# A change to a kernel

A Trainium2 kernel in raw Bass. Each change is traced through the code before it is run; then its result is given, and at the end why.

## The inputs

From the reference program:

~~~python
D_MODEL = 1024
BATCH = 1
SEQ = 512
DEPTH = 2
GRID_W = 64
CTX_LEN = 256
N_MOD = 9
FFN_DIM = 256 * ((8 * D_MODEL // 3 + 255) // 256)
SSD_P = 64
SSD_HEADS = D_MODEL // SSD_P
SSD_DI = SSD_HEADS * SSD_P
SSD_G = 2
SSD_N = 128
D_CONV = 5
CONV_CH = SSD_DI + 2 * SSD_G * SSD_N
CHUNK = 128
MLA_DN = 128
MLA_DR = 64
MLA_DV = 128
MLA_HEADS = D_MODEL // MLA_DV
MLA_Q_RANK = 3 * D_MODEL // 8
MLA_KV_RANK = D_MODEL // 4
GQA_HD = 64
GQA_HQ = D_MODEL // GQA_HD
GQA_HKV = GQA_HQ // 4
GQA_REP = GQA_HQ // GQA_HKV
WINDOW = 128
QBLK = 128
ROPE_BASE = 10000.0
EPS = 1e-6
N_EVEN = (DEPTH + 1) // 2
N_ODD = DEPTH // 2
_E0 = SSD_DI
_E1 = _E0 + CONV_CH
_E2 = _E1 + 2 * SSD_HEADS
_E3 = _E2 + MLA_Q_RANK
_E4 = _E3 + MLA_KV_RANK
E_SPLITS = [_E0, _E1, _E2, _E3, _E4]
E_IN = _E4 + MLA_DR
MIX_E = SSD_DI + MLA_HEADS * MLA_DV
O_SPLITS = [GQA_HQ * GQA_HD, GQA_HQ * GQA_HD + GQA_HKV * GQA_HD]
O_IN = GQA_HQ * GQA_HD + 2 * GQA_HKV * GQA_HD
F32 = jnp.float32
~~~

The reference program's inputs, by name, type and shape:

~~~text
x: float32 [1, 512, 1024]
c: float32 [1, 1024]
ctx: float32 [1, 256, 1024]
c_ctx: float32 [1024]
w_mod: float32 [2, 1024, 9216]
b_mod: float32 [2, 9216]
w_ff1_in: float32 [2, 1024, 5632]
w_ff1_out: float32 [2, 2816, 1024]
w_ff2_in: float32 [2, 1024, 5632]
w_ff2_out: float32 [2, 2816, 1024]
w_in_e: float32 [1, 1024, 3296]
conv_w: float32 [1, 5, 1536]
conv_b: float32 [1, 1536]
dt_bias: float32 [1, 2, 16]
a_log: float32 [1, 2, 16]
d_skip: float32 [1, 16]
ssd_norm: float32 [1, 1024]
mla_qa_norm: float32 [1, 384]
w_qb: float32 [1, 384, 1536]
mla_kv_norm: float32 [1, 256]
w_kvb: float32 [1, 256, 2048]
mla_qn_norm: float32 [1, 128]
mla_qr_norm: float32 [1, 64]
mla_kn_norm: float32 [1, 128]
mla_kr_norm: float32 [1, 64]
w_out_e: float32 [1, 2048, 1024]
w_in_o: float32 [1, 1024, 1536]
gqa_q_norm: float32 [1, 64]
gqa_k_norm: float32 [1, 64]
sink: float32 [1, 16]
w_out_o: float32 [1, 1024, 1024]
~~~

## The kernel

This version passes the check below. Parts that the changes do not touch are left out, as marked.

~~~python
from contextlib import ExitStack
import numpy as np
import concourse.bass as bass
from concourse import mybir
F32 = mybir.dt.float32
F32R = mybir.dt.float32r
ACT = mybir.ActivationFunctionType
ALU = mybir.AluOpType
AX = mybir.AxisListType.X
P = 128
D = 1024
DB = D // P
SEQ, CTX = 512, 256
T = SEQ + CTX
GRID_W = 64
LN_EXP = "natural_log_exp_and_others"
FFN = 2816
FB = FFN // P
EPS = 1e-6
NT = T // P
SEGS = ((0, SEQ, 0), (SEQ, T, 1))
Z0, XBC0, DT0, QA0, CKV0, KR0 = 0, 1024, 2560, 2592, 2976, 3232
HEADS, SP = 16, 64
MH, DN, DR, DV = 8, 128, 64, 128
QH, KVH, HD = 16, 4, 64
PART = (8, 8, 6)
RING = 4
SLOT = 8 * P
C_ID, C_ONE, C_BLK, C_UF, C_UB, C_TF, C_TB, C_MP, C_MN, C_SW, C_COS, C_SIN = (
    0, 128, 256, 384, 512, 640, 768, 896, 1024, 1152, 1280, 1792)
C_ALL = 2304
NEG = -1.0e30
VA_MOD, VA_C, VA_CC, VA_N = 0, 72, 80, 88
VB_MOD, VB_SSD, VB_QA, VB_KV, VB_QN, VB_KN, VB_QR, VB_KR, VB_GQ, VB_GK, VB_CB, VB_N = (
    0, 72, 80, 83, 85, 86, 87, 88, 89, 90, 91, 103)
VC_N = 60
# ... lines 37 to 87 left out
def build(nc, a, out):
# ... lines 89 to 91 left out
    with ExitStack() as ctx:
        def sb(name, cols):
            return ctx.enter_context(nc.sbuf_tensor(name, [P, cols], F32))
        def sem(name):
            return ctx.enter_context(nc.semaphore(name))
        ps = ctx.enter_context(nc.psum_tensor("ps", [P, 4096], F32))
        def pair(p, n=T):
            return ps[:, 1024 * p:1024 * p + n]
        HALF = T // 2
        def cuts(t):
            return [(c0, c0 + HALF) for c0 in (0, HALF)] if t == T else [(0, t)]
        def ps_at(p, c0, c1):
            b = c0 // HALF
            return ps[:, 1024 * p + 512 * b + c0 - HALF * b:1024 * p + 512 * b + c1 - HALF * b]
        def halves(p):
            return ps[:, 1024 * p:1024 * p + 1024].rearrange("p (b c) -> p b c", b=2)[:, :, 0:HALF]
        def two(x):
            return x.rearrange("p (b c) -> p b c", b=2)
        def bank(b, c0=0, c1=512):
            return ps[:, 512 * b + c0:512 * b + c1]
        h_sb = sb("h_sb", DB * T)
        arena = -(-nc.sbuf_base // 32) * 32
        def at(name, first, cols, dt=F32):
            return nc.alloc_sbuf_tensor_at(name, [P, cols], dt, offset=arena + 4 * first)
        u_sb = at("u_sb", 0, 8 * T)
# ... lines 117 to 121 left out
        m_sum = at("m_sum", 37 * T, 6 * D)
# ... lines 123 to 138 left out
        PADC = T + 8
# ... lines 140 to 147 left out
        WIN = 10 * P
# ... lines 149 to 162 left out
        def blocks_(x, t=T):
            return x[:, :].rearrange("p (b t) -> p b t", t=t)
# ... lines 165 to 176 left out
        def c_(at, n=P):
            return cst[:, at:at + n]
        ident, ones, blk64 = c_(C_ID), c_(C_ONE), c_(C_BLK)
        eps = small[:, 0:1]
        dtb, alog, aexp = small[0:32, 1:2], small[0:32, 2:3], small[0:32, 3:4]
        xin = u_sb[:, :].rearrange("p (n d) -> p n d", d=D)
        xtok = xin
        rows = rows[:, :].rearrange("p (n d) -> p n d", d=P)
        vt = vt[:, :].rearrange("p (n d) -> p n d", d=D)
        gv, btok = (x[:, :].rearrange("p (n d) -> p n d", d=256) for x in (gv, btok))
        btok_all, dtk_all = btok.rearrange("p n d -> p (n d)"), dtk[:, :]
        st = st[:, :].rearrange("p (d k n) -> p d k n", d=2, k=5)
        xdt = xdt[:, :].rearrange("p (b d n) -> p b d n", b=2, d=2)
        xw = xdt[:, 0, :, :]
        rr = rr[:, :].rearrange("p (b d n) -> p b d n", b=2, d=2)
        ee, mf = (x[:, :].rearrange("p (b n) -> p b n", b=2) for x in (ee, mf))
        gg = gg[:, :].rearrange("p (c d n) -> p c d n", c=NT, d=2)
        dtk = dtk[:, :].rearrange("p (k c h) -> p k c h", k=2, c=NT)
        dec = dec[:, :]
        wdt = wdt[:, :].rearrange("p (d c h) -> p d c h", d=2, c=NT)
        dcb = dec[:, 192:384].rearrange("p (c h) -> p c h", c=NT)
        kept = nc.dram_tensor("kept_u", (2, DB, P, T), F32R, kind="Internal").ap()
        const_in, x_in, rows_in = sem("const_in"), sem("x_in"), sem("rows_in")
        w_full = [sem(f"w_full{i}") for i in range(RING)]
        w_used = sem("w_used")
        eps_set = sem("eps_set")
        vec_t, vec_done, sc_done = sem("vec_t"), sem("vec_done"), sem("sc_done")
        xt_done, h_loaded = sem("xt_done"), sem("h_loaded")
        c_in = sem("c_in")
        m_full = [sem("m_full0"), sem("m_full1")]
        m_came = [sem(f"m_came{i}") for i in range(8)]
        m_used, m_mm, mod_raw, mod_done = sem("m_used"), sem("m_mm"), sem("mod_raw"), sem("mod_done")
        n_sq, n_ss, n_ln, n_rs, n_t, n_u = (sem("n_" + s) for s in ("sq", "ss", "ln", "rs", "t", "u"))
        n_lo, n_ac = sem("n_lo"), sem("n_ac")
        u_kept, u_back = sem("u_kept"), sem("u_back")
        hn_hi, hn_lo, at_oh, y_rnd, y_low = sem("hn_hi"), sem("hn_lo"), sem("at_oh"), sem("y_rnd"), sem("y_low")
        w_split_hi, w_split_lo = sem("w_split_hi"), sem("w_split_lo")
        f_silu, f_prod, f_hi, f_lo = sem("f_silu"), sem("f_prod"), sem("f_hi"), sem("f_lo")
        o_res = sem("o_res")
        hn_sq, hn_raw, hn_ss, hn_ln, hn_rs, hn_n, hn_rp, hn_sin, hn_cos, hn_fin = (
            sem("hn_" + s) for s in ("sq", "raw", "ss", "ln", "rs", "n", "rp", "sin", "cos", "fin"))
        v_mm, v_done = sem("v_mm"), sem("v_done")
        at_sc, at_m0, at_nm, at_ex, at_ri, at_pn, at_tr, at_pt, at_pv, at_o = (
            sem("at_" + s) for s in ("sc", "m0", "nm", "ex", "ri", "pn", "tr", "pt", "pv", "o"))
        kk_two, wn_tail = sem("kk_two"), sem("wn_tail")
        wn_sc, wn_mk, wn_mx, wn_m, wn_nm, wn_sk, wn_ex, wn_es, wn_l, wn_ri, wn_n0, wn_n1, wn_tr, wn_pt, wn_pv, wn_hi, wn_lo = (
            sem("wn_" + s) for s in ("sc", "mk", "mx", "m", "nm", "sk", "ex", "es", "l", "ri", "n0", "n1", "tr", "pt", "pv",
                                     "hi", "lo"))
        pj_ev = sem("pj_ev")
        cv_pad, cv_tap, cv_out, pad_zero = sem("cv_pad"), sem("cv_tap"), sem("cv_out"), sem("pad_zero")
        dt_abs, dt_exp, dt_ln, dt_dt, dt_da = (sem("dt_" + s) for s in ("abs", "exp", "ln", "dt", "da"))
        a_exp = sem("a_exp")
        tk_dt, tk_dtc, tk_x, tk_xc, tk_b, tk_bc = (sem("tk_" + s) for s in ("dt", "dtc", "x", "xc", "b", "bc"))
        dc_mm, dc_exp, dc_w = sem("dc_mm"), sem("dc_exp"), sem("dc_w")
        s_xw, s_mm, s_dec, s_st = sem("s_xw"), sem("s_mm"), sem("s_dec"), sem("s_st")
        g_mm, g_done = sem("g_mm"), sem("g_done")
        y_xdt, y_r, y_seg, y_sum, y_in, y_exp, y_e, y_m, y_t, y_s, y_x, y_mm, y_out = (
            sem("y_" + s) for s in ("xdt", "r", "seg", "sum", "in", "exp", "e", "m", "t", "s", "x", "mm", "out"))
        m_z, m_sq, m_ss, m_ln, m_rs, m_y = (sem("m_" + s) for s in ("z", "sq", "ss", "ln", "rs", "y"))
        out_t, out_c, out_st = sem("out_t"), sem("out_c"), sem("out_st")
        rk = lambda w: w.rearrange("(k p) n -> p k n", p=P)
        w_mod = [rk(a["w_mod"][l]) for l in range(2)]
# ... lines 239 to 243 left out
        def slot(s, k, m=P):
            return ring[:, s * SLOT:s * SLOT + k * m].rearrange("p (k m) -> p k m", m=m)
        class Filler:
            def __init__(self, sp):
                self.sp, self.n = sp, 0
            def put(self, parts, i=None, per=0, c=0):
# ... lines 250 to 253 left out
                else:
                    v = i * per + (self.n + c - RING + 1)
                    if not isinstance(v, int) or v > 0:
                        self.sp.wait_ge(w_used, v)
                for dst, src in parts(s):
                    self.sp.dma_start(dst, src).then_inc(w_full[s], 16)
                if i is None:
                    self.n += 1
        def landed(eng, n):
            eng.wait_ge(w_full[n % RING], 16 * LANDED[n])
        def block(w, k0, k, c0, m=P):
            return lambda s: [(slot(s, k, m), w[:, k0:k0 + k, bass.ds(c0, m)])]
        OUT = [(w_oute, 8, 8, T, 1, (o_hi, o_lo)), (w_oute, 0, 8, T, 1, (y_hi, y_lo)), (w_outo, 0, 8, SEQ, 4, (go_hi, go_lo))]
        FF_NORM = [0, 2, 3, 5]
        FF_T = [T, T, T, SEQ]
        PARTS = range(len(PART))
# ... lines 270 to 272 left out
        R_MLA, R_SSD, R_GQA = 0, 1, 2
        R_FF = lambda i_f, part: 3 + len(PART) * i_f + part
        RUN = ([R_FF(0, x) for x in PARTS] + [R_MLA, R_SSD] + [R_FF(1, x) for x in PARTS]
               + [R_FF(2, x) for x in PARTS] + [R_GQA] + [R_FF(3, x) for x in PARTS])
        RES = {r: DB * i for i, r in enumerate(RUN)}
        MODS = {(0, 0): [(0, 2), (1, 1), (1, 0)], (0, 1): [(1, 2), (2, 2)], (0, 2): [(2, 1), (2, 0)],
                (1, 0): [(3, 1), (3, 0), (3, 2)], (1, 1): [(4, 2)], (1, 2): [(4, 1), (4, 0)],
                (2, 0): [(5, 2)], (2, 2): [(5, 1), (5, 0)]}
        NORM_BY = {R_FF(0, 2): 1, R_SSD: 2, R_FF(1, 2): 3, R_FF(2, 2): 4, R_GQA: 5}
        MODS_AT = {1: (0, 2), 3: (1, 2), 4: (2, 2)}
        SEAM_BANK = {1: 4, 3: 2, 4: 4}
        JOBS = [(0, 1), (0, 0)] + [x for key in sorted(MODS) for x in MODS[key]]
        JOB = {x: i for i, x in enumerate(JOBS)}
        PIECES, n_first = {}, 16
        n_piece = n_first
        for key in sorted(MODS):
# ... lines 289 to 293 left out
        def sync_out(f, r):
            w, k0, nk = OUT[r][:3]
            with f.sp.Fori(1, DB // RING + 1) as i:
                for dd in range(-RING, 0):
                    f.put(block(w, k0, nk, i * (RING * P) + dd * P), i, RING, dd)
            f.n += DB
        BASE = {}
        n_ = 0
        def ff_names(i_f):
            return [x for part in PARTS for x in (("ffi", i_f, part), ("out", R_FF(i_f, part)))]
# ... lines 304 to 321 left out
        LANDED = []
        for i in range(n_):
            LANDED.append(transfers[i] + (LANDED[i - RING] if i >= RING else 0))
        FH = {(i_f, part): FB * i_f + sum(PART[:part]) for i_f in range(4) for part in PARTS}
        WIDE = [SLOT] * n_
# ... lines 327 to 333 left out
        def act_split(act, n):
            landed(act, n)
            if n > 1:
                act.wait_ge(w_used, n - 1)
            act.copy(w_hi[:, (n % 2) * SLOT:(n % 2) * SLOT + WIDE[n]],
                     ring[:, (n % RING) * SLOT:(n % RING) * SLOT + WIDE[n]]).then_inc(w_split_hi, 1)
        def act_split_in(act, i, c, base):
            n = base + c
            act.wait_ge(w_full[n % RING], i * 16 + 16 * LANDED[n])
            act.wait_ge(w_used, i * RING + (n - 1))
            act.copy(w_hi[:, (n % 2) * SLOT:(n % 2) * SLOT + SLOT],
                     ring[:, (n % RING) * SLOT:(n % RING) * SLOT + SLOT]).then_inc(w_split_hi, 1)
        def dve_split(dve, n, i=0):
            if isinstance(i, int):
                n, i = n + RING * i, 0
            dve.wait_ge(w_split_hi, i * RING + (n + 1))
            b, s = (n % 2) * SLOT, (n % RING) * SLOT
            dve.tensor_tensor(w_lo[:, b:b + WIDE[n]], ring[:, s:s + WIDE[n]], w_hi[:, b:b + WIDE[n]],
                              ALU.subtract).then_inc(w_split_lo, 1)
        def three_products(pe, p, n, k, hi, lo, t, start, stop, whole=False):
            wh, wl = (w[:, (n % 2) * SLOT + P * k:(n % 2) * SLOT + P * k + P] for w in (w_hi, w_lo))
            halved = t == T and not whole
            cs = cuts(t) if halved else [(c0, min(t, c0 + 512)) for c0 in range(0, t, 512)]
            for i, (w, x) in enumerate(((wh, hi), (wh, lo), (wl, hi))):
                for c0, c1 in cs:
                    mm = pe.matmul(ps_at(p, c0, c1) if halved else pair(p)[:, c0:c1], w, x[:, c0:c1],
                                   start=start and i == 0, stop=stop and i == 2)
            return mm
        def read_as(p, x, t):
            return (two(x), halves(p)) if t == T else (x, pair(p, t))
        def mod_group(g):
            return mod[:, 48 * g:48 * g + 48].rearrange("p (q d s) -> p q d s", q=3, d=8)
        def bmod(g):
            v = va if g < 3 else vb
            return v[:, g % 3 * 24:g % 3 * 24 + 24].rearrange("p (q d) -> p q d", q=3)
        NORM_T = [T, T, T, T, T, SEQ]
        NORM_RUN = range(6)
        NEXT = [("ffi", 0, 0), "even", ("ffi", 1, 0), ("ffi", 2, 0), "odd", ("ffi", 3, 0)]
        NORM_AFTER = [None, R_FF(0, 2), R_SSD, R_FF(1, 2), R_FF(2, 2), R_GQA]
        def h_ready(eng, n, d):
            if n == 0:
                eng.wait_ge(h_loaded, d + 1)
            else:
                eng.wait_ge(o_res, RES[NORM_AFTER[n]] + d + 1)
        def act_square(act, n, d):
# ... lines 379 to 383 left out
            else:
                first = 6 * (n - 1)
                if d < 2:
                    act.wait_ge(n_ss, 7 + n)
                    if first:
                        act.wait_ge(n_ac, first)
                else:
                    act.wait_ge(n_ac, first + max(1, d - 2))
            act.activation(sqn[:, d % 2, :t], h[:, d, :t], ACT.Square).then_inc(n_sq, 1)
        def pool_squares(pool, n):
            t = NORM_T[n]
            for d in range(1, DB - 1):
                pool.wait_ge(n_sq, 8 * n + d + 1)
                if d > 1:
                    pool.wait_ge(n_ac, 6 * (n - 1) + d - 1)
                pool.tensor_tensor(acc[:, :t], sqn[:, 0, :t] if d == 1 else acc[:, :t], sqn[:, d % 2, :t],
                                   ALU.add).then_inc(n_ac, 1)
        def act_norm(act, n):
            t = NORM_T[n]
# ... lines 403 to 419 left out
        def act_shift(act, n, run, d):
            t = NORM_T[n]
            act.wait_ge(n_t, 8 * run + d + 1)
            for t0, t1, s in SEGS:
                if t0 < t:
                    x = act.activation(u_hi[:, d, t0:t1], hid_f[:, d % 2, t0:t1], ACT.Identity,
                                       bias=mod_group(n)[:, 0, d, s:s + 1])
            x.then_inc(n_u, 1)
# ... lines 428 to 448 left out
        def dve_norm(dve, n):
# ... lines 450 to 453 left out
            dve.wait_ge(n_rs, n + 1)
            dve.wait_ge(mod_done, max(JOB[n, 0], JOB[n, 1]) + 1)
            for q in range(DB + 1):
                if q < DB:
# ... lines 458 to 461 left out
                if q == 6 and n in MODS_AT:
                    for slot_, job in enumerate(MODS[MODS_AT[n]]):
                        dve_mod(dve, job, slot_, SEAM_BANK[n])
        def dve_scale(dve, n, run, d):
            t = NORM_T[n]
            if d >= 2:
                dve.wait_ge(n_lo, 8 * run + d - 1)
            for t0, t1, s in SEGS:
                if t0 < t:
                    x = dve.scalar_tensor_tensor(out=hid_f[:, d % 2, t0:t1], in0=h[:, d, t0:t1],
                                                 scalar=mod_group(n)[:, 1, d, s:s + 1],
                                                 in1=rsn[:, t0:t1], op0=ALU.mult, op1=ALU.mult)
            x.then_inc(n_t, 1)
        def dve_low(dve, n, run, d):
            t = NORM_T[n]
            dve.wait_ge(n_u, 8 * run + d + 1)
            for t0, t1, s in SEGS:
                if t0 < t:
                    x = dve.scalar_tensor_tensor(out=u_lo[:, d, t0:t1], in0=hid_f[:, d % 2, t0:t1],
                                                 scalar=mod_group(n)[:, 0, d, s:s + 1],
                                                 in1=u_hi[:, d, t0:t1], op0=ALU.add, op1=ALU.subtract)
            x.then_inc(n_lo, 1)
        def mod_src(x, k):
            g, q = x
            return w_mod[g // 3][:, k, (g % 3 * 3 + q) * D:(g % 3 * 3 + q + 1) * D]
        def pool_mod_first(pool):
            for n in range(n_first):
                if n >= 8:
                    pool.wait_ge(m_used, n - 7)
                pool.dma_start(m_first[:, D * (n % 8):D * (n % 8) + D],
                               mod_src(JOBS[n // DB], n % DB)).then_inc(m_came[n % 8], 16)
        def pool_keep(pool):
            for d in range(DB):
                pool.wait_ge(n_lo, 8 * NORM_RUN[1] + d + 1)
                for e, x in enumerate((u_hi, u_lo)):
                    pool.dma_start(kept[e, d], x[:, d, :]).then_inc(u_kept, 16)
        def pool_fetch(pool):
            pool.wait_ge(u_kept, 32 * DB)
            pool.wait_ge(at_o, n_mla)
            for d in range(DB):
                for e, x in enumerate((u_hi, u_lo)):
                    pool.dma_start(x[:, d, :], kept[e, d]).then_inc(u_back, 16)
        def pool_mod(pool, i_f, part):
            if part == 0:
                pool.wait_ge(n_t, 8 * (NORM_RUN[FF_NORM[i_f]] + 1))
            for n, x, k, _ in PIECES[i_f, part]:
                if n >= n_first + 2:
                    pool.wait_ge(m_used, n - 1)
                pool.dma_start(m_in[:, D * (n % 2):D * (n % 2) + D], mod_src(x, k)).then_inc(m_full[n % 2], 16)
        def m_add(dve, w, k, slot_):
            for s in range(2):
                at_, by = m_sum[:, D * (2 * slot_ + s):D * (2 * slot_ + s) + D], sc[:, 2 * k + s:2 * k + s + 1]
                if k:
                    x = dve.scalar_tensor_tensor(out=at_, in0=w, scalar=by, in1=at_, op0=ALU.mult, op1=ALU.add)
                else:
                    x = dve.tensor_scalar(at_, w, by, None, ALU.mult)
            x.then_inc(m_used, 1)
        def dve_mod_first(dve, job):
            for k in range(DB):
                n = DB * job + k
                if n == 0:
                    dve.wait_ge(sc_done, 1)
                if k:
                    dve.wait_ge(m_used, n)
                dve.wait_ge(m_came[n % 8], 16 * (n // 8 + 1))
                m_add(dve, m_first[:, D * (n % 8):D * (n % 8) + D], k, job)
        def dve_mod_piece(dve, n, x, k, slot_, first, jobs):
            if k:
                dve.wait_ge(m_used, n - jobs + 1)
            elif first:
                dve.wait_ge(m_mm, first)
            dve.wait_ge(m_full[n % 2], 16 * ((n - n_first) // 2 + 1))
            m_add(dve, m_in[:, D * (n % 2):D * (n % 2) + D], k, slot_)
        def pe_mod(pe, x, slot_, used, first=4):
            pe.wait_ge(m_used, used)
            q = x[1]
            for d in range(DB):
                for s in range(2):
                    c0 = 16 * q + 2 * d + s
                    mm = pe.matmul(bank(first + slot_, c0, c0 + 1), m_sum[:, D * (2 * slot_ + s) + P * d:D * (2 * slot_ + s) + P * d + P],
                                   ones[:, 0:1], start=True, stop=True)
            mm.then_inc(m_mm, 1)
        def dve_mod(dve, x, slot_, first=4):
            g, q = x
            dve.wait_ge(m_mm, JOB[x] + 1)
            raw = bank(first + slot_, 16 * q, 16 * q + 16).rearrange("p (d s) -> p d s", s=2)
            m = mod_group(g)
            for s in range(2):
                y = dve.scalar_tensor_tensor(out=m[:, q, :, s], in0=raw[:, :, s],
                                             scalar=1.0 if q == 1 else 0.0, in1=bmod(g)[:, q, :],
                                             op0=ALU.add, op1=ALU.add)
            y.then_inc(mod_raw, 1)
            dve.wait_ge(mod_raw, JOB[x] + 1)
            dve.tensor_scalar(m[:, q, :, :], m[:, q, :, :], 0.5 if q == 2 and g % 3 != 1 else 1.0, None,
                              ALU.mult).then_inc(mod_done, 1)
        def sync_ffi(f, i_f, part):
            def body(i):
                for jj in range(2):
                    for up in range(2):
                        col = up * FFN + (sum(PART[:part]) + jj) * P
                        f.put(block(w_ffi[i_f], 0, 8, i * (2 * P) + col), i, 4, 2 * jj + up)
            body(0)
            with f.sp.Fori(1, PART[part] // 2) as i:
                body(i)
            f.n += 2 * PART[part]
        def pe_ffi(pe, i_f, part):
            t, b, m = FF_T[i_f], FH[i_f, part], BASE["ffi", i_f, part]
            if part:
                pe.wait_ge(o_res, RES[R_FF(i_f, part - 1)] + DB - 1)
            def body(i):
                for jj in range(2):
                    if isinstance(i, int) and jj == 0 and part == 0:
                        for k in range(DB + 1):
                            for up in range(2):
                                kk = k - up
                                if k == 0 and up == 0 or k == 1 and up == 1:
                                    v = b - 1
                                    if v > 0:
                                        pe.wait_ge((f_silu, f_prod)[up], v)
# ... lines 581 to 588 left out
                        continue
                    if isinstance(i, int) and jj == 1 and part == 0 and FF_NORM[i_f] in MODS_AT:
                        pe.wait_ge(mod_raw, JOB[MODS[MODS_AT[FF_NORM[i_f]]][-1]] + 1)
                    if part and isinstance(i, int) and jj == 1:
                        pe.wait_ge(o_res, RES[R_FF(i_f, part - 1)] + DB)
                    for up, sem_ in ((0, f_silu), (1, f_prod)):
                        v = b + jj - 1
                        if not isinstance(i, int):
                            pe.wait_ge(sem_, i * 2 + v)
                        elif v > 0:
# ... lines 599 to 607 left out
        def act_ffi(act, i_f, part):
            t, n, b = FF_T[i_f], BASE["ffi", i_f, part], FH[i_f, part]
            def body(i):
                for jj in range(2):
                    for up in range(2):
                        c = 2 * jj + up
                        if not part and isinstance(i, int) and not i and c < 3:
                            continue
                        if isinstance(i, int):
                            act_split(act, n + c)
                        else:
                            act_split_in(act, i, c, n)
                    if not isinstance(i, int) or jj:
                        round_hidden(act, i * 2 + (jj - 1), 1 - jj, i * 2 + (b + jj), t)
                    if not part and isinstance(i, int) and not i and not jj:
# ... lines 623 to 636 left out
        def round_hidden(act, j, q, done, t):
            act.wait_ge(f_prod, done)
            dst = hid_hi[:, j:j + 1, :t] if isinstance(j, int) else hid_hi[:, bass.ds(j, 1), :t]
            act.copy(dst, hid_f[:, q:q + 1, :t]).then_inc(f_hi, 1)
        def mods_used(i_f, part):
            return PIECES[i_f, part][-1][0] + 1
        def dve_prod(dve, q, t):
            if t == T:
                return dve.tensor_tensor(two(hid_f[:, q, :]), two(hid_f[:, q, :]), halves(2 + q), ALU.mult)
            return dve.tensor_tensor(hid_f[:, q, :t], hid_f[:, q, :t], pair(2 + q, t), ALU.mult)
        def dve_ffi(dve, i_f, part):
            pieces = PIECES.get((i_f, part))
            t, n, b = FF_T[i_f], BASE["ffi", i_f, part], FH[i_f, part]
            rounds = PART[part]
            def mods(i, jj, spot):
                if pieces is None:
                    return
                late = 0 if part else 3
                spots, u = 3 * rounds - late, (2 * i + jj) * 3 + spot - late
                jobs = len(MODS[i_f, part])
                for piece in pieces[u * len(pieces) // spots:(u + 1) * len(pieces) // spots] if u >= 0 else []:
                    dve_mod_piece(dve, *piece, JOB[MODS[i_f, part][0]], jobs)
            def body(i):
                for jj in range(2):
# ... lines 661 to 671 left out
                    if part or not isinstance(i, int) or i or jj:
                        dve_split(dve, n + 2 * jj + 1, i)
                    mods(i, jj, 1)
                    if not isinstance(j, int) or j >= 0:
                        dve.wait_ge(f_hi, i * 2 + (b + jj))
                        d = (lambda x: x[:, j:j + 1, :t] if isinstance(j, int) else x[:, bass.ds(j, 1), :t])
                        dve.tensor_tensor(d(hid_lo), hid_f[:, q:q + 1, :t], d(hid_hi), ALU.subtract).then_inc(f_lo, 1)
                    mods(i, jj, 2)
            if pieces is not None:
                for i in range(PART[part] // 2):
                    body(i)
# ... lines 683 to 686 left out
        def act_out(act, r):
            w, k0, nk, t, g, src = OUT[r]
            n = NORM_BY.get(r)
            if n:
                act.preload_act_table_set(LN_EXP)
            for d in range(2 if r < 3 else 0, DB):
                act_split(act, BASE["out", r] + d)
                if r >= 3 and d == 1:
                    round_hidden(act, nk - 1, (nk - 1) % 2, FH[src] + nk, t)
                if n and d >= 2:
                    act_square(act, n, d - 2)
        def dve_out_ff(dve, r):
# ... lines 699 to 701 left out
            for x in range(DB if last else DB + 2):
# ... lines 703 to 708 left out
                if x == 1:
                    dve.wait_ge(f_hi, FH[i_f, part] + nk)
                    dve.tensor_tensor(hid_lo[:, nk - 1, :t], hid_f[:, q, :t], hid_hi[:, nk - 1, :t],
                                      ALU.subtract).then_inc(f_lo, 1)
                jobs = [] if last else MODS.get((i_f, part), [])
                if jobs and x == 2:
                    dve_mod(dve, jobs[0], 0)
                    dve.wait_ge(mod_done, JOB[jobs[0]] + 1)
                if x == DB + 1 and part + 1 < len(PART):
                    dve_split(dve, BASE["ffi", i_f, part + 1])
                if x >= 2:
                    dve_residual(dve, r, x - 2)
                if x == 6:
                    for slot_, job in enumerate(jobs):
                        if slot_:
                            dve_mod(dve, job, slot_)
        def pe_out(pe, r):
            w, k0, nk, t, g, src = OUT[r]
            ff = r >= 3
            if ff:
                pe.wait_ge(f_lo, FH[src] + nk - 1)
            mods = MODS.get(src, []) if ff and r not in NORM_BY else []
            hi, lo = (hid_hi, hid_lo) if ff else src
            for d in range(DB):
                if RES[r] + d > 1:
                    pe.wait_ge(o_res, RES[r] + d - 1)
                n = BASE["out", r] + d
                pe.wait_ge(w_split_lo, n + 1)
                for k in range(nk):
                    if ff and d == 0 and k == nk - 1:
                        pe.wait_ge(f_lo, FH[src] + nk)
                    if r == R_SSD and d == 0:
                        pe.wait_ge(y_low, k + 1)
                    mm = three_products(pe, d % 2, n, k, hi[:, k], lo[:, k], t, k == 0, k == nk - 1)
                mm.then_inc(w_used, 1)
                if d < len(mods):
                    pe_mod(pe, mods[d], d, mods_used(*src))
        def dve_residual(dve, r, d):
            t, g = OUT[r][3:5]
            dve.wait_ge(w_used, BASE["out", r] + d + 1)
            whole = t < T
            for t0, t1, s in SEGS if whole else ((0, HALF, 0), (HALF, SEQ, 0), (SEQ, T, 1)):
                if t0 < t:
                    x = dve.scalar_tensor_tensor(out=h[:, d, t0:t1],
                                                 in0=pair(d % 2)[:, t0:t1] if whole else ps_at(d % 2, t0, t1),
                                                 scalar=mod_group(g)[:, 2, d, s:s + 1],
                                                 in1=h[:, d, t0:t1], op0=ALU.mult, op1=ALU.add)
            x.then_inc(o_res, 1)
        def dve_out(dve, r):
            b = BASE["out", r]
            for d in range(DB):
                if d + 2 < DB:
                    dve_split(dve, b + d + 2)
                dve_residual(dve, r, d)
        GAIN = {"qn": VB_QN, "kn": VB_KN, "qr": VB_QR, "kr": VB_KR, "gq": VB_GQ, "gk": VB_GK}
        WIDTH = {"qa": 384, "ckv": 256, "kr": 64, "qn": 128, "kn": 128, "qr": 64, "gk": 64, "gq": 64}
        DST = {"qa": qa, "ckv": ckv, "qn": qn, "kn": kn, "qr": qr, "gk": gk, "gq": gq}
        def dst_of(it):
            if it["kind"] == "gk":
                return gk[:, 2 * it["i"], :]
            return kr if it["kind"] == "kr" else DST[it["kind"]][:, it["i"], :]
        def gain_of(it):
            k = {"qa": VB_QA + it["i"], "ckv": VB_KV + it["i"]}.get(it["kind"], GAIN.get(it["kind"]))
            return vb[:, k:k + 1]
        def item_chunk(it):
            kind, i = it["kind"], it["i"]
            if kind == "qa":
# ... lines 776 to 791 left out
        def item_in(it):
            return {"qn": (3, qa_hi, qa_lo), "qr": (3, qa_hi, qa_lo),
                    "kn": (2, ckv_hi, ckv_lo)}.get(it["kind"], (8, u_hi, u_lo))
        def sync_items(f, m0, m1):
            for m in range(m0, m1):
                f.put(item_chunk(items[m]))
        def pe_items(pe, m0, m1, norm_n):
            base = BASE["even" if m0 == 0 else "odd"]
            for q in range(m0, m1 + 2):
# ... lines 801 to 826 left out
                if m0 <= m < m1:
                    it = items[m]
                    pe.wait_ge(hn_sq, m + 1)
                    if m == m0:
                        pe.wait_ge(mod_raw, JOB[MODS[MODS_AT[norm_n]][-1]] + 1)
                    if it["start"] and it["norm"] > 0:
                        pe.wait_ge(hn_ln, it["norm"])
# ... lines 834 to 839 left out
                if m0 <= m < m1 and items[m]["rope"]:
                    it = items[m]
                    pe.wait_ge(hn_n, it["norm"] + 1)
                    if it["nrope"] > 0:
                        pe.wait_ge(hn_sin, it["nrope"])
                    pe.matmul(bank(6), c_(C_SW), dst_of(it)[:, 0:SEQ], start=True, stop=True).then_inc(hn_rp, 1)
        def act_items(act, m0, m1, base):
            act.preload_act_table_set(LN_EXP)
            for q in range(m0, m1 + 1):
                if q < m1:
# ... lines 850 to 855 left out
                    dst, src = read_as(q % 2, sqh[:, q % 2, :t], t)
                    act.activation(dst, src, ACT.Square).then_inc(hn_sq, 1)
                    if it["kind"] == "kn" and it["i"] == 0:
                        act.wait_ge(u_kept, 32 * DB)
                    dst, src = read_as(q % 2, dst_of(it)[:, :t], t)
                    act.activation(dst, src, ACT.Identity, scale=gain_of(it)).then_inc(hn_raw, 1)
                m = q - 1
                if m0 <= m and items[m]["stop"]:
# ... lines 864 to 878 left out
        def dve_items(dve, m0, m1):
            base = BASE["even" if m0 == 0 else "odd"]
            for m in range(m0, m1 + 1):
                if m < m1:
                    dve_split(dve, base + m - m0 + 2)
                    if items[m]["stop"]:
                        dve_head_norm(dve, m)
                if m > m0 and items[m - 1]["rope"]:
                    dve_rope(dve, items[m - 1])
# ... lines 888 to 902 left out
        def dve_rope(dve, it):
            nr = it["nrope"]
            d, tmp = dst_of(it)[:, 0:SEQ], rope_t[:, :]
            dve.wait_ge(hn_rp, nr + 1)
            if nr:
                dve.wait_ge(hn_fin, nr)
            dve.tensor_tensor(tmp, cst[:, C_SIN:C_SIN + SEQ], bank(6), ALU.mult).then_inc(hn_sin, 1)
            dve.tensor_tensor(d, d, cst[:, C_COS:C_COS + SEQ], ALU.mult).then_inc(hn_cos, 1)
            dve.wait_ge(hn_sin, nr + 1)
            dve.wait_ge(hn_cos, nr + 1)
            dve.tensor_tensor(d, d, tmp, ALU.add).then_inc(hn_fin, 1)
        def sync_v(f, which):
            for half in range(2):
                if which == "e":
                    src = w_kvb.rearrange("p k (h n) -> p k h n", n=DN + DV)[:, :, 4 * half:4 * half + 4, DN:DN + DV]
                    f.put(lambda s, src=src: [(slot(s, 2, 512)[:, k, :].rearrange("p (h n) -> p h n", n=DV),
                                               src[:, k]) for k in range(2)])
                else:
                    f.put(block(w_ino, 4 * half, 4, (QH + KVH) * HD, 256))
        def v_products(pe, out, xh, xl, n, k, m, start, stop):
            b = (n % 2) * SLOT + m * k
            for i, (x, w) in enumerate(((xh, w_hi), (xl, w_hi), (xh, w_lo))):
                mm = pe.matmul(out, x, w[:, b:b + m], start=start and i == 0, stop=stop and i == 2)
            return mm
# ... lines 927 to 955 left out
        def dve_v_e(dve):
            dve.wait_ge(u_kept, 32 * DB)
            for half in range(2):
                for i in range(NT):
                    if i < NT - 1:
                        dve.wait_ge(v_mm, 5 * half + i + 1)
                    else:
                        dve.wait_ge(w_used, BASE["v_e"] + half + 1)
                    dve.tensor_copy(vt[:, i, 512 * half:512 * half + 512], bank((half * NT + i) % 4)).then_inc(v_done, 1)
                dve_split(dve, BASE["out", R_MLA] + half)
        def dve_v_o(dve):
            for i in range(NT):
                if i < NT - 1:
                    dve.wait_ge(v_mm, 10 + i + 1)
                else:
                    dve.wait_ge(w_used, BASE["v_o"] + 2)
                dve.tensor_copy(gv[:, i, :], bank(i, 0, 256)).then_inc(v_done, 1)
# ... lines 973 to 1071 left out
        WU = []
# ... lines 1073 to 1084 left out
        NWU = len(WU)
# ... lines 1086 to 1091 left out
        def win(u, c0, c1):
            return ps[:, 1536 * (u % 2) + c0:1536 * (u % 2) + c1]
        def pool_keys(pool):
            for b in range(2):
                pool.wait_ge(hn_fin, items[n_even + b]["nrope"] + 1)
                pool.wait_ge(hn_n, items[n_even + b]["norm"] + 1)
                for e in range(2):
                    pool.tensor_copy(gk[64 * e:64 * e + 64, 2 * b + 1, :], gk[64:128, 2 * b, :]).then_inc(kk_two, 1)
                pool.wait_ge(kk_two, 3 * b + 2)
                pool.tensor_copy(gk[64:128, 2 * b, :], gk[0:64, 2 * b, :]).then_inc(kk_two, 1)
# ... lines 1102 to 1180 left out
        def dve_window(dve):
            for u in range(NWU + 3):
                if u < NWU:
# ... lines 1184 to 1188 left out
                    dve.tensor_tensor(s, c_(mk, w).rearrange("p (o n) -> p o n", o=1).broadcast_to([P, 2, w]), s,
                                      ALU.add).then_inc(wn_mk, 1)
                    dve.wait_ge(wn_mk, u + 1)
                    c = x["first"][1]
# ... lines 1193 to 1202 left out
                if 0 <= i < NWU:
                    f, n = gst[:, i % 4], WU[i]["n"]
                    dve.wait_ge(wn_ex, 2 * i + 2)
                    dve.wait_ge(wn_es, i + 1)
                    dve.tensor_tensor(f[:, 4, :], f[:, 4, :], f[:, 5, :], ALU.add).then_inc(wn_l, 1)
                    dve.wait_ge(wn_l, i + 1)
                    dve.reciprocal(f[:, 6, :], f[:, 4, :]).then_inc(wn_ri, 1)
# ... lines 1210 to 1218 left out
        PJ = [("dt", 0)] + [("c", i) for i in range(12)] + [("z", i) for i in range(8)]
        def sync_proj(f):
            f.put(block(w_ine, 0, 8, DT0))
            for i in range(12):
                f.put(block(w_ine, 0, 8, XBC0 + P * i))
            for i in range(8):
                f.put(block(w_ine, 0, 8, Z0 + P * i))
# ... lines 1226 to 1272 left out
        def dve_proj(dve):
# ... lines 1274 to 1283 left out
            for i in range(len(PJ) - 2):
                dve_split(dve, b + i + 2)
                if i == 12:
                    dve.wait_ge(dt_ln, 1)
                    dve.scalar_tensor_tensor(out=dtw[:, 3, :], in0=dtw[:, 0, :], scalar=0.0, in1=dtw[:, 2, :],
                                             op0=ALU.max, op1=ALU.add).then_inc(dt_dt, 1)
                    dve.wait_ge(dt_dt, 1)
                    dve.wait_ge(a_exp, 1)
# ... lines 1292 to 1299 left out
                for tap in range(5):
                    w = vc[:, 12 * tap + i:12 * tap + i + 1]
                    if tap:
                        dve.wait_ge(cv_tap, 5 * i + tap)
                        dve.scalar_tensor_tensor(out=y, in0=pad[:, i % 2, tap:tap + n], scalar=w, in1=y,
                                                 op0=ALU.mult, op1=ALU.add).then_inc(cv_tap, 1)
                    else:
                        dve.tensor_scalar(y, pad[:, i % 2, 0:n], w, None, ALU.mult).then_inc(cv_tap, 1)
        ORDER = ((4, 5, 0, 1, 2, 3), (5, 4, 3, 2, 1, 0))
# ... lines 1309 to 1345 left out
        def pe_decay(pe):
            pe.wait_ge(tk_dtc, 1)
            pe.wait_ge(pj_ev, len(PJ))
            pe.matmul(bank(0, 0, 96), c_(C_UF), dtk[:, 1, :, 0:16], start=True, stop=True)
            pe.matmul(bank(0, 96, 192), c_(C_UB), dtk[:, 1, :, 16:32], start=True, stop=True)
            pe.matmul(bank(0, 192, 384), ones, dtk[:, 1, :, :], start=True, stop=True).then_inc(dc_mm, 1)
        def act_decay(act):
            act.wait_ge(dc_mm, 1)
            act.activation(dec[:, 0:384], bank(0, 0, 384), ACT.Exp).then_inc(dc_exp, 1)
        STEPS = [(g, dr_, k) for g in range(2) for k in range(5) for dr_ in range(2)]
        def head_bc(v, n):
            return v.rearrange("p (h o) -> p h o", o=1).broadcast_to([P, v.shape[-1], n])
# ... lines 1358 to 1371 left out
        def pe_states(pe, g):
            for q in range(10 * g, 10 * g + 10):
# ... lines 1374 to 1382 left out
                pe.matmul(bank(6 + q % 2), btok[:, c, P * g:P * g + P], xw[:, q % 2, :],
                          start=True, stop=True).then_inc(s_mm, 1)
        def dve_states(dve, g):
            ndec = 8 * g
            for q in range(10 * g, 10 * g + 10):
# ... lines 1388 to 1401 left out
                dve.wait_ge(s_mm, q + 1)
                dve.tensor_tensor(s, s, bank(6 + q % 2), ALU.add).then_inc(s_st, 1)
        def pe_gram(pe, g):
            for c in range(NT):
                q = NT * g + c
                if q % NT >= 2:
                    pe.wait_ge(g_done, 2 * (q - 1))
                elif g == 1:
                    pe.wait_ge(s_st, 20)
                else:
                    pe.wait_ge(s_st, 10)
                t0 = P * c
                pe.matmul(bank(6 + c % 2, 0, P), bc[:, g, t0:t0 + P], bc[:, 2 + g, t0:t0 + P],
                          start=True, stop=True).then_inc(g_mm, 1)
        def dve_gram(dve, g):
            for c in range(NT):
                dve.wait_ge(g_mm, NT * g + c + 1)
                for dr_, tri in ((0, C_TF), (1, C_TB)):
                    dve.tensor_tensor(gg[:, c, dr_, :], c_(tri), bank(6 + c % 2, 0, P), ALU.mult).then_inc(g_done, 1)
        YU = [(g, c, hf) for g in range(2) for c in range(NT) for hf in range(2)]
# ... lines 1422 to 1442 left out
        def directions(c):
            return [dr_ for dr_ in range(2) if ORDER[dr_].index(c)]
        def both_to(v):
            return sum(len(directions(x[1])) == 2 for x in YU[:v + 1])
        def wait_skip(eng, v):
            if len(directions(YU[v][1])) == 2:
                eng.wait_ge(y_x, both_to(v))
            else:
                eng.wait_ge(y_s, v + 1)
        def y_bank(v, n, c0=0, c1=512):
            return bank(4 * (v % 2) + n, c0, c1)
        def pe_y(pe, g):
            for v in range(12 * g, 12 * g + 13):
                if v < 12 * g + 12:
# ... lines 1457 to 1463 left out
                    pe.matmul(y_bank(v, 0), c_(C_UF), rr[:, v % 2, 0, :], start=True, stop=False)
                    pe.matmul(y_bank(v, 0), c_(C_UB), rr[:, v % 2, 1, :], start=False, stop=True).then_inc(y_seg, 1)
                    if v >= 2:
                        pe.wait_ge(y_e, v - 1)
# ... lines 1468 to 1501 left out
        def act_y(act, g):
            for v in range(12 * g, 12 * g + 12):
                _, c, hf = YU[v]
                act.wait_ge(y_seg, v + 1)
                act.activation(y_bank(v, 0), y_bank(v, 0), ACT.Exp).then_inc(y_exp, 1)
                act.wait_ge(y_sum, v + 1)
                if v >= 2:
                    act.wait_ge(y_t, v - 1)
                c0, c1 = 256 * directions(c)[0], 256 * directions(c)[-1] + 256
                act.activation(ee[:, v % 2, 512 + c0:512 + c1], y_bank(v, 1, c0, c1), ACT.Exp).then_inc(y_e, 1)
        def dve_y(dve, g):
            for v in range(12 * g, 12 * g + 13):
# ... lines 1514 to 1527 left out
                if w >= 12 * g:
# ... lines 1529 to 1531 left out
                    if len(directions(cw)) == 2:
                        dve.wait_ge(y_s, w + 1)
                        dve.tensor_tensor(y, y, y_bank(w, 2, 256, 512).rearrange("p (b t) -> p b t", b=2),
                                          ALU.add).then_inc(y_x, 1)
                if v < 12 * g + 12:
                    c0, c1 = 256 * directions(c)[0], 256 * directions(c)[-1] + 256
# ... lines 1538 to 1541 left out
                if w >= 12 * g:
                    dve.wait_ge(y_mm, w + 1)
                    wait_skip(dve, w)
                    dve.tensor_tensor(y, y, y_bank(w, 3, 0, 256).rearrange("p (b t) -> p b t", b=2), ALU.add).then_inc(y_out, 1)
                if v < 12 * g + 12:
                    dve.wait_ge(y_t, v + 1)
# ... lines 1548 to 1553 left out
        def pool_merge(pool):
            pool.wait_ge(y_out, 24)
            for b in range(8):
                pool.tensor_tensor(xs[:, b, :], xs[:, b, :], z[:, b, :], ALU.mult).then_inc(m_z, 1)
# ... lines 1558 to 1576 left out
        def pe_merge(pe):
            pe.wait_ge(y_out, 24)
            for b in range(8):
                pe.wait_ge(m_sq, b + 1)
                for c0, c1 in ((0, 512), (512, T)):
                    mm = pe.matmul(pair(2 + b // 4)[:, c0:c1], ones, sqn[:, b % 2, c0:c1], start=b % 4 == 0, stop=b % 4 == 3)
                mm.then_inc(m_ss, 1)
# ... lines 1584 to 1596 left out
        def sync_ff(f, i_f):
            for part in PARTS:
                sync_ffi(f, i_f, part)
                sync_out(f, R_FF(i_f, part))
        def pe_ff(pe, i_f):
            for part in PARTS:
                pe_ffi(pe, i_f, part)
                pe_out(pe, R_FF(i_f, part))
        def act_ff(act, i_f):
            for part in PARTS:
                act_ffi(act, i_f, part)
                act_out(act, R_FF(i_f, part))
        def dve_ff(dve, i_f):
            for part in PARTS:
                dve_ffi(dve, i_f, part)
                dve_out_ff(dve, R_FF(i_f, part))
        def act_mla_out(act):
            b = BASE["out", R_MLA]
            for d in range(DB):
                act_split(act, b + d + 2)
        def dve_mla_out(dve):
            b = BASE["out", R_MLA]
            for d in range(DB):
                if d < DB - 1:
                    dve_split(dve, b + d + 2)
                dve_residual(dve, R_MLA, d)
            dve_split(dve, b + DB + 1)
        block_ = ctx.enter_context(nc.Block())
        @block_.sync
        def _(sp):
            f = Filler(sp)
            for i, src in enumerate((a["c"][0], a["c_ctx"])):
                sp.dma_start(ct[:, 8 * i:8 * i + 8], src.rearrange("(k p) -> p k", p=P),
                             allow_slow_non_contiguous=True).then_inc(c_in, 16)
            sp.dma_start(cst[:, :], a["shape_constants"]).then_inc(const_in, 16)
            for n in range(NT):
                src = a["x"][0, P * n:P * n + P, :] if n < 4 else a["ctx"][0, P * (n - 4):P * (n - 3), :]
                sp.dma_start(xin[:, n, :], src).then_inc(x_in, 16)
            flat = lambda x: x.rearrange("l (n p) -> l n p", p=P)
            for dst, src in [
# ... lines 1637 to 1660 left out
            ]:
                sp.dma_start(dst, src, allow_slow_non_contiguous=True).then_inc(rows_in, 16)
            sync_ff(f, 0)
            assert f.n == BASE["even"]
# ... lines 1665 to 1838 left out
INPUTS = ["x", "c", "ctx", "c_ctx", "w_mod", "b_mod", "w_ff1_in", "w_ff1_out", "w_ff2_in", "w_ff2_out",
# ... lines 1840 to 1842 left out
def kernel(**inputs):
# ... lines 1844 to 1850 left out
    for name, v in arrays.items():
        sent[f"in_{name}"] = v
        aps[name] = nc.dram_tensor(f"in_{name}", v.shape, mybir.dt.from_np(v.dtype), kind="ExternalInput").ap()
    out = nc.dram_tensor("out_h", (SEQ, D), F32, kind="ExternalOutput").ap()
# ... lines 1855 to 1858 left out
~~~

## The check

Each version is built for the chip and then run in the instruction-level simulator with its race detector on. The run must end, and the outputs must be finite and agree with the reference within bounds. A version can fail by a data race, a semaphore race, a deadlock, NaN or inf, wrong values, a read of memory that it has not written, or a refusal by the build. The simulator fills memory that was never written with NaN and refuses most reads of bytes that still belong to an earlier tile.

## Change 1, to the kernel above

~~~diff
--- before.py
+++ after.py
@@ -205,7 +205,7 @@
         c_in = sem("c_in")
         m_full = [sem("m_full0"), sem("m_full1")]
         m_came = [sem(f"m_came{i}") for i in range(8)]
-        m_used, m_mm, mod_raw, mod_done = sem("m_used"), sem("m_mm"), sem("mod_raw"), sem("mod_done")
+        m_used, m_fold, m_mm, mod_raw, mod_done = sem("m_used"), sem("m_fold"), sem("m_mm"), sem("mod_raw"), sem("mod_done")
         n_sq, n_ss, n_ln, n_rs, n_t, n_u = (sem("n_" + s) for s in ("sq", "ss", "ln", "rs", "t", "u"))
         n_lo, n_ac = sem("n_lo"), sem("n_ac")
         u_kept, u_back = sem("u_kept"), sem("u_back")
@@ -532,6 +532,29 @@
                 dve.wait_ge(m_mm, first)
             dve.wait_ge(m_full[n % 2], 16 * ((n - n_first) // 2 + 1))
             m_add(dve, m_in[:, D * (n % 2):D * (n % 2) + D], k, slot_)
+            if k == DB - 1 and x in HALVED:
+                dve.wait_ge(m_used, n + 1)
+                dve_fold(dve, x, slot_)
+        HALVED = [x for key in sorted(MODS) if key not in MODS_AT.values() for x in MODS[key]]
+        HALF_BANKS = ((4, 7), (5, 6), (4, 7))
+        def dve_fold(dve, x, slot_):
+            c, e = D * 2 * slot_, D * 2 * slot_ + D
+            n = HALVED.index(x) + 1
+            dve.tensor_tensor(m_sum[0:64, c:c + D], m_sum[0:64, c:c + D], m_sum[64:128, c:c + D], ALU.add)
+            dve.tensor_tensor(m_sum[64:128, e:e + D], m_sum[0:64, e:e + D], m_sum[64:128, e:e + D],
+                              ALU.add).then_inc(m_fold, 1)
+        def pe_mod_halves(pe, x, slot_):
+            pe.wait_ge(m_fold, HALVED.index(x) + 1)
+            top, low = HALF_BANKS[slot_]
+            if slot_ == 2:
+                pe.wait_ge(mod_raw, JOB[x] - 1)
+            for d in range(DB):
+                c0 = 16 * x[1] + 2 * d
+                c, e = D * 2 * slot_ + P * d, D * (2 * slot_ + 1) + P * d
+                pe.matmul(bank(top, c0, c0 + 1), m_sum[0:64, c:c + P], ones[0:64, 0:1], start=True, stop=True)
+                mm = pe.matmul(bank(low, c0, c0 + 1), m_sum[64:128, e:e + P], ones[64:128, 0:1],
+                               start=True, stop=True)
+            mm.then_inc(m_mm, 1)
         def pe_mod(pe, x, slot_, used, first=4):
             pe.wait_ge(m_used, used)
             q = x[1]
@@ -543,11 +566,17 @@
             mm.then_inc(m_mm, 1)
         def dve_mod(dve, x, slot_, first=4):
             g, q = x
+            other = x in HALVED
+            if other:
+                top, low = HALF_BANKS[slot_]
+                first = top - slot_
             dve.wait_ge(m_mm, JOB[x] + 1)
             raw = bank(first + slot_, 16 * q, 16 * q + 16).rearrange("p (d s) -> p d s", s=2)
             m = mod_group(g)
             for s in range(2):
-                y = dve.scalar_tensor_tensor(out=m[:, q, :, s], in0=raw[:, :, s],
+                y = dve.scalar_tensor_tensor(out=m[:, q, :, s], in0=raw[:, :, s] if not other or not s else
+                                             bank(low, 16 * q, 16 * q + 16).rearrange(
+                                                 "p (d s) -> p d s", s=2)[:, :, 0],
                                              scalar=1.0 if q == 1 else 0.0, in1=bmod(g)[:, q, :],
                                              op0=ALU.add, op1=ALU.add)
             y.then_inc(mod_raw, 1)
@@ -742,7 +771,7 @@
                     mm = three_products(pe, d % 2, n, k, hi[:, k], lo[:, k], t, k == 0, k == nk - 1)
                 mm.then_inc(w_used, 1)
                 if d < len(mods):
-                    pe_mod(pe, mods[d], d, mods_used(*src))
+                    pe_mod_halves(pe, mods[d], d)
         def dve_residual(dve, r, d):
             t, g = OUT[r][3:5]
             dve.wait_ge(w_used, BASE["out", r] + d + 1)
~~~

### Trace

1. The hunks in order.
   - Semaphores: adds `m_fold`.
   - `dve_mod_piece`: after the `k == 7` piece of a job in `HALVED`, waits `m_used >= n + 1` and calls `dve_fold`.
   - New `HALVED`, `HALF_BANKS = ((4, 7), (5, 6), (4, 7))`, `dve_fold` (two Vector adds in `m_sum`) and `pe_mod_halves` (K = 64 matmuls on partitions 0:64 and 64:128 into two banks, incrementing `m_mm`).
   - `dve_mod`: for a halved job, s = 0 comes from bank `top` and s = 1 from bank `low`, column `16q + 2d`.
   - `pe_out`: calls `pe_mod_halves(pe, mods[d], d)` in place of `pe_mod`, so its wait on `m_used` goes.

2. Membership and order. `MODS_AT` has values (0,2), (1,2), (2,2), so `HALVED` takes keys (0,0), (0,1), (1,0), (1,1), (2,0): (0,2),(1,1),(1,0),(1,2),(2,2),(3,1),(3,0),(3,2),(4,2),(5,2), ten jobs. `pe_out` builds `mods` only if `r not in NORM_BY`, which excludes `R_FF(0,2)`, `R_FF(1,2)` and `R_FF(2,2)`, the same three keys. So every job reaching `pe_mod_halves` is in `HALVED`, and the seam jobs keep `first` from `SEAM_BANK`. JOBS 0 and 1, (0,1) and (0,0), are not in it either. `HALVED` is assigned below `dve_mod_piece` but before any engine body calls it, so the name resolves.

3. Fold counts. `m_add` increments `m_used` once per piece, so after piece n it is n + 1; the added wait matches and covers the s = 1 accumulate, with the s = 0 one ahead of it on the same queue. `m_fold` is incremented once per fold. PE waits for `HALVED.index(x) + 1`: 1 for (0,2), 5 for (2,2), 10 for (5,2). That equals the count when the last pieces come in `MODS` order. The lines filling `PIECES` are partly left out; the printed wait `n - jobs + 1` fits k-major order with jobs inner. The unused local `n` is harmless. Only the second add increments, but the first precedes it on Vector, the pattern `m_add` also uses. The counts close.

4. Reuse of `m_sum`. Slot 0 has c = 0, e = 1024; slot 2 has c = 4096, e = 5120, ending at 6144 = 6·D, in bounds. The next key's k = 0 waits `m_mm >= first`, for key (0,1) `JOB[(1,2)] = 5`, so all five earlier jobs' matmuls are complete before slot 0 is overwritten. Folded bytes are read as `m_sum[0:64, c...]` and `m_sum[64:128, e...]`, exactly the fold's two outputs. Arithmetic: s = 0 sums 128 partitions through 64 folded rows, s = 1 likewise. Values would be right if the instructions ran.

5. PSUM banks against the products. `three_products(pe, d % 2, ...)` uses pairs 0 and 1, banks 0–3. Bank 7 is new for mods. Its previous reader is `dve_prod` on pair 3; the last FFN column has q = 1 for 8 or 6 columns. Could the d = 0 matmul into bank 7 race it? PE at d = 0, k = nk − 1 waits `f_lo >= FH[src] + nk`; `f_lo` follows `f_hi`, which follows `f_prod`. The read is over. Afterwards part + 1 may write pair 2 after `o_res >= RES + 7`, i.e. residual d = 6 at x = 8, past the mods at x = 6. Pair 3 at jj = 1 waits for one more. Both ends close.

6. Reuse of banks 4 and 7 by slot 2. For x = (1,0), `JOB` = 4 and the wait is `mod_raw >= 3`. Job (0,2) is job 2 and raises `mod_raw` to 3 after both its bank reads. Could that wait deadlock? Vector runs `dve_mod(jobs[0], 0)` at x = 2, needing `m_mm >= 3`, which PE gives after d = 0. Then residual 0 raises `o_res`, needed by PE at d = 2 anyway. No cycle. Slots 1 and 2 are consumed at x = 6, after PE's d = 1 and d = 2. For key (1,0), x = (3,2), the same distance of two jobs holds.

7. Row tiles on TensorE. Is concurrent writing from row tiles 0 and 64 a collision? The Trainium skill's PSUM page warns that different row tiles may not access one bank at once. Here the pair goes to banks 4/7 or 5/6, always distinct; the following d writes again from tile 0 to `top` and tile 64 to `low`. Each bank sees one row tile within a job, and the slot 2 reuse keeps the same assignment. Operands `m_sum[64:128]` and `ones[64:128]` share a start partition. Every matmul is start and stop, so cleared bits in the bank hurt nothing.

8. `dve_mod` operands: top gives `first = top - slot_`, so `first + slot_` is 4, 5, 4; low gives 7, 6, 7. s = 0 reads column 16q + 2d of top, s = 1 the same of low: both written by step 7's matmuls. One PSUM input plus SBUF `bmod`: legal.

9. Operands of the fold itself. First add:
   `dve.tensor_tensor(m_sum[0:64, c:c + D], m_sum[0:64, c:c + D], m_sum[64:128, c:c + D], ALU.add)`.
   in0 starts at partition 0, in1 at partition 64; both are SBUF tensors. Second add: in0 `m_sum[0:64, e...]` at 0, in1 `m_sum[64:128, e...]` at 64. Is that allowed on Vector? The Trainium skill's page on VectorE perf modes states that the compiler back end compares the start partitions of the SBUF inputs of `tensor_tensor`, among others, and refuses the instruction with NCC_IBIR297 when they differ. Starts 0 and 64 differ in both adds, for each of ten jobs. The start addresses are static, so nothing hides them from that comparison. The printed kernel's other shift across partitions, `pool_keys`, uses `tensor_copy` with a single input on GpSimd, outside that rule.

10. Would the fold hang instead, were it built? By the same page's model the first add is an A instruction; the second has a different output quadrant (2 against 0), so it is held until the first finishes. The refusal comes first in any case, since the version is built for the chip before it runs.

11. Weighing. Semaphore counts, bank reuse, row tiles and values close on printed lines. The one fault is certain on every schedule: two SBUF inputs of one Vector `tensor_tensor` that start at partitions 0 and 64. The forecast is that the build refuses the kernel at `dve_fold`; the remaining doubt is whether the check's build reaches that back-end comparison, without which the version would likely pass.

Verdict before the run: the build refuses it (chance of passing: 13 in 100).

### Result

The version passed the check. It also gave the right result on a Trainium2 chip.

## Why change 1 passed

A near version failed with a data race:

~~~text
PsumBankConflict: PSUM bank conflict (core 0): PE WRITE(ps) and the earlier DVE READ(ps) both use PSUM bank 7, partitions 0-31, and nothing orders them: the earlier instruction is DVE instruction #162 and engine PE is only synchronized with DVE instructions through #159.
Prior Instruction I-20258 : DVE TensorScalarPtr out=[dt.float32@mod_set+33:[[288, 128], [2, 8]]] in=[dt.float32@ps_set+3616:[[4096, 128], [2, 8]], 0, dt.float32@va_set+16:[[88, 128], [1, 8]]] op0=AluOpType.add reverse0=False op1=AluOpType.add reverse1=False apply_transpose=False is_tensor_scalar_addr=False is_scalar_tensor_tensor=True is_tensor_tensor_scan=False negate_second_output=False  update:S[mod_raw]++1
[cut]
~~~

From that version to this one:

~~~diff
--- before.py
+++ after.py
@@ -537,4 +537,5 @@
                 dve_fold(dve, x, slot_)
         HALVED = [x for key in sorted(MODS) if key not in MODS_AT.values() for x in MODS[key]]
+        HALF_BANKS = ((4, 7), (5, 6), (4, 7))
         def dve_fold(dve, x, slot_):
             c, e = D * 2 * slot_, D * 2 * slot_ + D
@@ -545,9 +546,12 @@
         def pe_mod_halves(pe, x, slot_):
             pe.wait_ge(m_fold, HALVED.index(x) + 1)
+            top, low = HALF_BANKS[slot_]
+            if slot_ == 2:
+                pe.wait_ge(mod_raw, JOB[x] - 1)
             for d in range(DB):
                 c0 = 16 * x[1] + 2 * d
                 c, e = D * 2 * slot_ + P * d, D * (2 * slot_ + 1) + P * d
-                pe.matmul(bank(4 + slot_, c0, c0 + 1), m_sum[0:64, c:c + P], ones[0:64, 0:1], start=True, stop=True)
-                mm = pe.matmul(bank(7, 64 * slot_ + c0, 64 * slot_ + c0 + 1), m_sum[64:128, e:e + P], ones[64:128, 0:1],
+                pe.matmul(bank(top, c0, c0 + 1), m_sum[0:64, c:c + P], ones[0:64, 0:1], start=True, stop=True)
+                mm = pe.matmul(bank(low, c0, c0 + 1), m_sum[64:128, e:e + P], ones[64:128, 0:1],
                                start=True, stop=True)
             mm.then_inc(m_mm, 1)
@@ -563,5 +567,8 @@
         def dve_mod(dve, x, slot_, first=4):
             g, q = x
-            other = first == 4 and x in HALVED
+            other = x in HALVED
+            if other:
+                top, low = HALF_BANKS[slot_]
+                first = top - slot_
             dve.wait_ge(m_mm, JOB[x] + 1)
             raw = bank(first + slot_, 16 * q, 16 * q + 16).rearrange("p (d s) -> p d s", s=2)
@@ -569,5 +576,5 @@
             for s in range(2):
                 y = dve.scalar_tensor_tensor(out=m[:, q, :, s], in0=raw[:, :, s] if not other or not s else
-                                             bank(7, 64 * slot_ + 16 * q, 64 * slot_ + 16 * q + 16).rearrange(
+                                             bank(low, 16 * q, 16 * q + 16).rearrange(
                                                  "p (d s) -> p d s", s=2)[:, :, 0],
                                              scalar=1.0 if q == 1 else 0.0, in1=bmod(g)[:, q, :],
~~~

The riskiest place is PSUM bank sharing between the halves of successive jobs. The rule is in the message and on the PSUM skill page: two engines may not touch one bank and quadrant unordered.

The near version put every slot's lower half in bank 7. The message's Vector read starts at `ps` column 3616 = 7·512 + 32, which is q = 2, slot 0. Its output, `mod` + 33, is group 0, q = 2, s = 1, so this is `dve_mod` of job (0, 2). The conflicting PE write is not printed in full. The printed waits leave slot 1's `bank(7, 64 * slot_ + c0, ...)` after output block d = 1: different columns, same bank, and there PE waits for no residual of this run. Slot 2's write at d = 2 comes behind residual 0, which Vector issues after the read.

Now `HALF_BANKS = ((4, 7), (5, 6), (4, 7))` sends slot 1 to banks 5 and 6. Slot 2 returns to 4 and 7 behind `pe.wait_ge(mod_raw, JOB[x] - 1)`. For (1, 0) that is 3, reached by the increment on job (0, 2)'s second read. At d = 2 PE has also waited for residual 0, which Vector issues after that `dve_mod`, so the new wait may be a second guard (not run without it).

Bank against row tile stays fixed: in `pe_mod_halves`, banks 4 and 5 take the matmuls over operand partitions 0:64, banks 6 and 7 those over 64:128.

The trace in hindsight. Step 9 went wrong. From `m_sum[0:64, c:c + D], m_sum[64:128, c:c + D]` it took the VectorE page's NCC_IBIR297 as a certain refusal, without establishing that this check applies it; step 11 named that doubt and still gave passing only 13 in 100. Step 10's "The refusal comes first in any case" and step 11's "The one fault is certain on every schedule" are false for the same reason. The build and the chip accepted the adds, so the result and that sentence disagree for this path.

The same page gives a hang model for such pairs on trn2, which should have made the hang, not the refusal, the question. Step 10 examined only the first add. The second is also an A; its output starts in quadrant 2, so a next Vector instruction writing SBUF from partition 0, such as `m_add`, is held by the model.

Steps 6 and 8 named the right banks but never asked whether slot 1's write could meet slot 0's unfinished read. `if d < len(mods)` puts slot 1's write at d = 1, where the `o_res` wait covers no residual of this run, and the message confirms that nothing orders the pair, so the separate banks carry the case. The other counts recheck.

To carry over. When a change splits PSUM results between banks, check each job's write against the previous job's Vector read by bank, not column. For two SBUF inputs in different quadrants, work through the hang model before treating a back-end refusal as certain.
